# A change to a kernel

A Trainium2 kernel in raw Bass for eight cores. Each change is traced through the code before it is run; then its result is given, and at the end why.

## The inputs

From the reference program:

~~~python
D_MODEL = 2048
BATCH = 8
SEQ = 2048
DEPTH = 1
SSM_WIDTH = D_MODEL // 2
SSM_GROUP = 16
SSM_GROUPS = SSM_WIDTH // SSM_GROUP
SSM_STATE = 64
DT_MIN = 1e-3
DT_MAX = 1e-1
CONV_WIDTH = D_MODEL // 2
CONV_K = 3
D_FF = 5504
EPS = 1e-6
IN_COLS = SSM_WIDTH + 3 * CONV_WIDTH + 2 * D_MODEL
kernel_name = "hybrid_s5_shortconv_macaron_block"
def setup_inputs(seed: int = 0) -> dict:
    key = jax.random.key(seed)
    ks = jax.random.split(key, 32)
    f32 = jnp.float32
    D, F, W, CW, G, N, C = D_MODEL, D_FF, SSM_WIDTH, CONV_WIDTH, SSM_GROUPS, SSM_STATE, SSM_GROUP
    def nrm(k, shape, scale):
        return jax.random.normal(k, shape, f32) * scale
    def gain(k, n):
        return 1.0 + 0.02 * jax.random.normal(k, (n,), f32)
    return {
        "x": jax.random.normal(ks[0], (BATCH, SEQ, D), f32),
        "ffn1_norm": gain(ks[1], D),
        "ffn1_w_gate": nrm(ks[2], (D, F), D ** -0.5),
        "ffn1_w_up": nrm(ks[3], (D, F), D ** -0.5),
        "ffn1_w_down": nrm(ks[4], (F, D), F ** -0.5),
        "mix_norm": gain(ks[5], D),
        "w_in": nrm(ks[6], (D, IN_COLS), D ** -0.5),
        "ssm_lambda_re": -0.5 + 0.01 * jax.random.normal(ks[7], (G, N), f32),
        "ssm_lambda_im": math.pi * jnp.broadcast_to(jnp.arange(N, dtype=f32), (G, N))
                         + 0.01 * jax.random.normal(ks[8], (G, N), f32),
        "ssm_log_dt": jax.random.uniform(ks[9], (G,), f32, math.log(DT_MIN), math.log(DT_MAX)),
        "ssm_b_re": nrm(ks[10], (G, N, C), (2 * C) ** -0.5),
        "ssm_b_im": nrm(ks[11], (G, N, C), (2 * C) ** -0.5),
        "ssm_c_re": nrm(ks[12], (G, C, N), N ** -0.5),
        "ssm_c_im": nrm(ks[13], (G, C, N), N ** -0.5),
        "ssm_d": nrm(ks[14], (W,), 1.0),
        "ssm_w_glu": nrm(ks[15], (W, W), W ** -0.5),
        "ssm_b_glu": nrm(ks[16], (W,), 0.01),
        "ssm_w_out": nrm(ks[17], (W, D), W ** -0.5),
        "conv_w": nrm(ks[18], (CONV_K, CW), CONV_K ** -0.5),
        "conv_b": nrm(ks[19], (CW,), 0.01),
        "conv_w_out": nrm(ks[20], (CW, D), CW ** -0.5),
        "w_o": nrm(ks[21], (D, D), D ** -0.5),
        "ffn2_norm": gain(ks[22], D),
        "ffn2_w_gate": nrm(ks[23], (D, F), D ** -0.5),
        "ffn2_w_up": nrm(ks[24], (D, F), D ** -0.5),
        "ffn2_w_down": nrm(ks[25], (F, D), F ** -0.5),
        "final_norm": gain(ks[26], D),
    }
~~~

## The kernel

This version passes the check below. Parts that the changes do not touch are left out, as marked.

~~~python
import numpy as np
import concourse.bass as bass
import concourse.mybir as mybir
from concourse.bass_utils import run_bass_kernel_spmd
F32 = mybir.dt.float32
BF16 = mybir.dt.bfloat16
AF = mybir.ActivationFunctionType
ALU = mybir.AluOpType
D = 2048
S = 2048
ND = D // 128
FF = 5504
NF = FF // 128
CH = 1024
NCH = S // CH
L = 8
NM = CH // L
W = 1024
G = 64
TWO_PI = float(2 * np.pi)
MAGIC = 12582912.0
C_G1, C_GM, C_G2, C_CW, C_CB, C_SD, C_BG, C_SC2PI, C_GF = 0, 16, 32, 48, 72, 80, 88, 96, 97
WT = 2048
NB = 16
SWB = 4 * 192 + 4 * 128 + 4 * 256
SWI = 4 * 192
TBM = NM + 1
NSLOT = 6
I_R, I_INIT, I_LAST, I_COSL, I_SINL, I_T6, I_T7 = range(7)
LEAD = 3
NNB = 5
FGROUPS = ((0, 14), (14, 14), (28, 15))
HALF = 7
HROWS = ((0, 0), (1, 0), (0, 1), (1, 1))
DROWS = ((0, 0), (0, 1), (1, 0), (1, 1))
class Unit:
    def __init__(self, uid, kind, c, n, nk, loads, rows, info):
        self.uid, self.kind, self.c, self.n, self.nk, self.loads, self.rows, self.info = uid, kind, c, n, nk, loads, rows, info
        self.bank = {}
        self.seven = False
def work_order():
    steps, loads, side, units = [], [], [], []
# ... lines 43 to 45 left out
    def weight(*src):
        loads.append(src)
        return len(loads) - 1
    def tick(n=1):
        for _ in range(n):
            for g in list(side):
                try:
                    next(g)
                except StopIteration:
                    side.remove(g)
    def drain():
        while side:
            tick()
    def unit(kind, c, n, nk, srcs, rows, **info):
        u = Unit(len(units), kind, c, n, nk, [weight(*s) for s in srcs], rows, info)
        units.append(u)
        return u
    def part(u, k):
        u.bank[k] = rot["n"] % rot["banks"]
        rot["n"] += 1
        steps.append(("mm", u, k))
        steps.append(("ep", u, k))
    def whole(u, after=None):
        for k in range(4):
            part(u, k)
            tick()
    def finish(u):
        steps.append(("w", u, "P4"))
        steps.append(("c", u, "c12"))
        if u.kind == "gu":
            steps.append(("c", u, "m1"))
        else:
            steps.append(("c", u, "r21"))
        steps.append(("c", u, "c21"))
        if u.kind == "gu":
            steps.append(("c", u, "m0"))
            pair(u)
        late["unit"] = None
    def pair(u):
        if u.info.get("pair") is not None:
            steps.append(("at", u.info["s"], u.info["g"], u.info["pair"]))
    def stored(u, i):
        if u.kind == "dn":
            steps.append(("h_store", u, i))
            home[u.c, 2 * u.n + i] = (u.info["slot"], i, u.uid)
    def seven(u, nxt, first_done=False, early=None, ahead=None):
        u.seven = True
        u.info["set"] = late["n"] % 2
        late["n"] += 1
        p = late["unit"]
        if not first_done:
            steps.append(("w", u, "P1"))
            steps.append(("c", u, "t1"))
        if early is not None:
            early.info["set"] = late["n"] % 2
            steps.append(("w", early, "P1"))
            steps.append(("c", early, "t1"))
        if ahead is not None:
            ahead(0)
        if p is not None and p.kind == "dn":
            for q in ("r22", "c22", "x", "r12", "c12", "r21"):
                steps.append(("c", p, q))
            stored(p, 0)
        elif p is not None:
            steps.append(("c", p, "c12"))
            steps.append(("s", u, 3))
            steps.append(("c", p, "m1"))
            steps.append(("s", u, 4))
        tick()
        steps.append(("w", u, "P6"))
        steps.append(("c", u, "t2"))
        if p is not None:
            steps.append(("w", p, "P4"))
            steps.append(("c", p, "c21"))
            if p.kind == "gu":
                steps.append(("c", p, "m0"))
                pair(p)
        if ahead is not None:
            ahead(1)
        if p is not None:
            stored(p, 1)
        tick()
        if nxt is not None:
            steps.append(("s", nxt, 1))
        steps.append(("w", u, "P5"))
        steps.append(("c", u, "t5"))
        if nxt is not None:
            steps.append(("s", nxt, 2))
        tick()
        steps.append(("w", u, "P2"))
        if u.kind == "dn":
            if nxt is not None:
                steps.append(("s", nxt, 3))
                steps.append(("s", nxt, 4))
        else:
            steps.append(("c", u, "x"))
            if nxt is not None and nxt.info.get("first") and nxt.kind == "dn":
                steps.append(("s", nxt, 3))
                steps.append(("s", nxt, 4))
        steps.append(("w", u, "P7"))
        if u.kind != "dn":
            steps.append(("c", u, "c22"))
        tick()
        steps.append(("w", u, "P3"))
        late["unit"] = u
    def begin_seven(u):
        late["sums"].extend([("s", u, k) for k in (1, 2, 3, 4)])
        late["sums"] = None
    def norm_load(tag, c, d):
        steps.append(("a_load", tag, c, d, home.get((c, d))))
    def rows_load(tag, c, d):
        k = rot["nb"]
        rot["nb"] += 1
        steps.append(("n_load", tag, c, d, k, home.get((c, d))))
        return k
    def apply(tag, c, gcol):
        for d in range(NNB):
            norm_load(tag, c, d)
        yield
        yield
        for d in range(ND):
            steps.append(("n_apply", tag, d, gcol))
            if d + NNB < ND:
                norm_load(tag, c, d + NNB)
            if d >= 8 and tag in (1, 4, 5):
                steps.append(("ut", tag, d - 8))
            yield
            if d % 2:
                yield
    def first_sums(prepare):
        for _ in range(22):
            yield
        for _ in prepare:
            pass
        for j in range(8):
            steps.append(("ut", 0, j))
            yield
    def x_stat(c):
        ks = [rows_load("x%d" % c, c, d) for d in range(2)]
# ... lines 185 to 195 left out
    def final_rows():
        for d in range(ND):
            k = rows_load("f", 0, d)
            yield
            yield
            yield
            yield
            steps.append(("f_out", d, k))
            yield
            yield
# ... lines 206 to 233 left out
    def then(*gens):
        for g in gens:
            for _ in g:
                yield
    def rows_units(s, us, last, scale, src_x, nxt):
        for u in us:
            u.info.update(scale=scale, last=last, tag=s + 2, slot=(u.n if u.kind == "wo" else rot["h"]) % 3, final=last and s == 5)
            rot["h"] += 1
        ahead = nxt if nxt is not None else iter(())
        def load(u, i):
            steps.append(("h_load", u, i, None if src_x else home[u.c, 2 * u.n + i]))
        for u in us[:2]:
            load(u, 0)
            load(u, 1)
        for k, u in enumerate(us):
            for p in range(4):
                part(u, p)
                next(ahead, None)
                if p % 2:
                    i = p // 2
                    if not u.info["final"]:
                        steps.append(("h_store", u, i))
                        home[u.c, 2 * u.n + i] = (u.info["slot"], i, u.uid)
                    if last:
                        steps.append(("h_sq", u, i))
                    if k + 2 < len(us):
                        load(us[k + 2], i)
                tick()
                if k == len(us) - 1 and p == 1:
                    late["sums"] = []
                    steps.append(late["sums"])
        for _ in ahead:
            pass
    def rows_seven(s, us, src_x, nxt):
        for u in us:
            u.info.update(scale=0.5, last=False, tag=s + 2, slot=rot["h"] % 3, final=False)
            rot["h"] += 1
        def load(u, i):
            steps.append(("h_load", u, i, None if src_x else home[u.c, 2 * u.n + i]))
        load(us[0], 0)
        load(us[0], 1)
        for k, u in enumerate(us):
            n1 = us[k + 1] if k + 1 < len(us) else None
            seven(u, n1 or nxt, first_done=(k == 1), early=us[1] if k == 0 else None, ahead=None if n1 is None else (lambda i, n1=n1: load(n1, i)))
# ... lines 278 to 316 left out
    def mixer(s, c, nxt):
        todo = {}
        def at(u, *st):
            todo.setdefault(u, []).append(st)
# ... lines 321 to 347 left out
        if c + 1 < NCH:
            steps.append(("carry",))
        gates = []
        rot["banks"] = 6
        def gate(i):
            gates.append(unit("ga", c, i, 8, (("gate", 2 * i), ("gate", 2 * i + 1)), HROWS, s=s, end=(i == 15)))
        gate(0)
        for k in range(4):
            part(gates[0], k)
        for mp in range(4):
            w = weight("glu", mp)
            for q in range(2):
                for h in range(2):
                    steps.append(("glu", c, 2 * mp + q, h, w, q, 6 + rot["z"] % 2))
                    rot["z"] += 1
        woc = weight("oc", 0)
        for i in range(1, 17):
            if i < 16:
                gate(i)
                nwoc = weight("oc", i)
                for k in range(4):
                    part(gates[i], k)
            for h in range(2):
                for q in range(2):
                    steps.append(("zz", c, i - 1, h, q, woc, 6 + rot["z"] % 2))
                    rot["z"] += 1
                steps.append(("merge", c, i - 1, h))
            woc = nwoc
        ds = [unit("wo", c, p, 8, (("wo", 2 * p), ("wo", 2 * p + 1)), DROWS, first=(p == 0), s=s) for p in range(8)]
        rows_units(s, ds, True, 1.0, False, apply(*nxt))
    steps.append(("begin",))
    for d in range(ND):
        steps.append(("b_load", 0, d))
    for d in range(ND):
# ... lines 382 to 400 left out
    for st in steps:
        flat.extend(st if isinstance(st, list) else [st])
    return flat, loads, units
class Known:
    def __init__(self, before):
        self.before = before
        self.now = {}
        self.n = {}
    def add(self, name, step, key):
        self.n[name] = self.n.get(name, 0) + step
        assert (name, key) not in self.now, (name, key)
        self.now[name, key] = self.n[name]
        return step
    def val(self, name, key):
        return 1 if self.before is None else self.before[name, key]
def build():
    return build_pass(build_pass(None)[1])[0]
def build_pass(before):
    nc = bass.Bass("TRN2", target_bir_lowering=False)
    known = Known(before)
    ORDER, LOADS, UNITS = work_order()
    sem = {}
    def sm(name):
        if name not in sem:
            sem[name] = nc.alloc_semaphore(name=name)
        return sem[name]
    def one(name, *key):
        return known.add(name, 1, key)
    def dma(name, *key):
        return known.add(name, 16, key)
    def at(name, *key):
        return known.val(name, key)
    for name in ("pe", "act", "dve"):
        sm(name)
    def din(name, shape, dt=F32):
        return nc.dram_tensor(name, list(shape), dt, kind="ExternalInput").ap()
    def dscr(name, shape, dt):
        return nc.dram_tensor(name, list(shape), dt, kind="Internal").ap()
# ... lines 439 to 455 left out
    out = nc.dram_tensor("out", [NCH, D, CH], F32, kind="ExternalOutput").ap()
# ... lines 457 to 463 left out
    SBB = (nc.sbuf_base + 63) // 64 * 64
    SBE = nc.sbuf_usable_end
    nc.sbuf_tensor("fence", [128, SBE - SBB - 64], mybir.dt.uint8).__enter__()
    def size(shape, dt):
        n = 2 if dt == BF16 else 4
        for s_ in shape[1:]:
            n *= s_
        return (n + 31) // 32 * 32
    def buf(name, shape, dt, off):
        assert off % 32 == 0 and SBB + off + size(shape, dt) <= SBE, (name, off)
        return nc.alloc_sbuf_tensor_at(name, list(shape), dt, offset=SBB + off)
    class Heap:
        def __init__(self, off, end):
            self.off, self.end = off, end
        def __call__(self, name, shape, dt=F32):
            t = buf(name, shape, dt, self.off)
            self.off += size(shape, dt)
            assert self.off <= self.end, (name, self.off, self.end)
            return t
    pb = [nc.psum_tensor("pb%d" % i, [128, 512], F32).__enter__() for i in range(8)]
    O_U = 0
    O_UX = O_U + 32768
    O_RING = O_UX + 24576
    O_S = O_RING + NSLOT * 4096
    O_T = O_S + 12288
    O_C = O_T + 16384
# ... lines 490 to 498 left out
    O_R = const.off
    O_END = SBE - SBB
    uT = buf("uT", [128, ND, CH], BF16, O_U)
    ring = [buf("ring%d" % i, [128, WT], BF16, O_RING + 4096 * i) for i in range(NSLOT)]
    tmp = [buf("tmp%d" % k, [128, 512], F32, O_T + 2048 * k) for k in range(8)]
# ... lines 504 to 507 left out
    O_HB = O_R + 53248
# ... lines 509 to 519 left out
    TB = [mh("TB%d" % k, [128, 2, 4, TBM]) for k in range(2)]
    a1 = mh("a1_", [128, 4, NM])
    a2 = mh("a2_", [128, 4, NM])
    Z = [mh("Z%d" % k, [128, 4, TBM]) for k in range(2)]
    W1 = [mh("W1_%d" % k, [128, 4, NM], BF16) for k in range(2)]
    W2 = [mh("W2_%d" % k, [128, 4, NM], BF16) for k in range(2)]
    ysb = [mh("ysb%d" % k, [128, 4, NM]) for k in range(2)]
    yre = mh("yre", [128, CH])
    v32 = mh("v32", [128, CH])
    mv = Heap(mh.off, O_END)
    vst = [mv("vst%d" % k, [128, CH]) for k in range(2)]
    zt = buf("zt", [128, 10, NM], F32, mh.off)
    ms = Heap(O_S, O_T)
    vbf = [ms("vbf%d" % k, [128, CH], BF16) for k in range(2)]
    cacc = [ms("cacc%d" % k, [128, CH]) for k in range(2)]
    ya2 = buf("ya2", [128, 8, CH], BF16, O_R + 32768)
    mg = buf("mg", [128, 16, CH], BF16, O_R + 49152)
    hbM = [[buf("hbm%d%d" % (q, i), [128, CH], F32, O_R + 4096 * (2 * q + i)) for i in range(2)] for q in range(3)]
    sqM = buf("sqm", [128, CH], F32, O_R + 32768)
# ... lines 539 to 541 left out
    dt_, ld_, th, ph, t0, t1, t2, fre, fim = [hh(n + "_s", [128, G]) for n in ("dt", "ld", "th", "ph", "t0", "t1", "t2", "fre", "fim")]
# ... lines 543 to 545 left out
    CK = hh("CK", [128, G, 16])
# ... lines 547 to 570 left out
    def smv(i):
        return sml[:, i, :]
    def col(k):
        return vec[:, k:k + 1]
    def gsl(b):
        return slice(4 * b, 4 * b + 4)
    def hcols(h):
        return slice(512 * h, 512 * h + 512)
    def hrow(u, i):
        if u.info["final"] and 2 * u.n + i < 14:
            return hfin[2 * u.n + i]
        return hin(u, i)
    def hin(u, i):
        return (hbM if u.kind == "wo" else hbF)[u.info["slot"]][i]
    def hsem(u, i):
        return "%d%d" % (u.info["slot"], i)
    NBOF = {}
    for st in ORDER:
        if st[0] == "n_load":
            NBOF[st[4]] = nbF[st[4] % 2]
    UBY = {}
    for u in UNITS:
        UBY[u.kind, u.c, u.info["s"], u.info.get("g", 0), u.n] = u
    GU_END = {u.info["s"]: u for u in UNITS if u.kind in ("gu", "ga") and u.info["end"]}
    BEFORE, in_slot = {}, {}
    for u in UNITS:
        if u.kind in ("dn", "wo"):
            BEFORE[u.uid] = in_slot.get(u.info["slot"])
            in_slot[u.info["slot"]] = u
    CONV_END = {c: UBY["bb", c, 2 + c, 0, 3] for c in range(NCH)}
    ZRING = {}
    for st in ORDER:
# ... lines 603 to 606 left out
    FREED = dict(ZRING)
# ... lines 608 to 610 left out
    FIRST7 = {}
    for st in ORDER:
        if st[0] == "w":
            FIRST7.setdefault((st[1].kind, st[1].info["s"], st[1].info.get("g", 0), st[2]), st[1].uid)
    def gu_done(u):
        return ("w", u.uid, "P4") if u.seven else ("mm", u.uid, 3)
    def is_first(u, p):
        return FIRST7[u.kind, u.info["s"], u.info.get("g", 0), p] == u.uid
    def bank(u, p):
        return 3 * u.info["set"] + {"P1": 0, "P2": 0, "P6": 1, "P7": 1, "P4": 1, "P5": 2, "P3": 2}[p]
    def pe_program(e):
        bank_free = {}
        def wait_bank(k):
            if k in bank_free:
                e.wait_ge(sem[bank_free[k][0]], at(*bank_free[k]))
        def wait_weight(w):
            e.wait_ge(sm("ring%d" % (w % NSLOT)), 16 * (w // NSLOT + 1))
        def stat_mm(tag, h, b):
            wait_bank(b)
            e.matmul(pb[b][:], ones[:], acc[:, hcols(h)], start=True, stop=True).then_inc(sem["pe"], one("pe", "stat", tag, h))
            bank_free[b] = ("act", "root", tag, h)
        e.wait_ge(sem["dve"], at("dve", "cst"))
        for st in ORDER:
            k0 = st[0]
            if k0 == "mm":
# ... lines 636 to 650 left out
                elif u.kind == "dn":
                    nk = u.info["nf"]
                    if u.info["first"] and k == 0:
                        f0 = FGROUPS[u.info["g"]][0]
                        for ul in UNITS:
                            if ul.kind == "gu" and ul.info["s"] == u.info["s"] and ul.info["end"] and f0 <= ul.n < f0 + nk:
                                e.wait_ge(sem["dve"], at("dve", "mul", ul.uid, 0 if ul.seven else 1))
                    rhs = act
                else:
                    if u.info["first"] and k == 0:
                        e.wait_ge(sem["dve"], at("dve", "merge", u.c, 15, 1))
                    rhs = mg
                for kc in range(nk):
                    ins = e.matmul(pb[b][:], ring[wn % NSLOT][:, kc * 128:(kc + 1) * 128], rhs[:, kc, hcols(h)], start=(kc == 0), stop=(kc == nk - 1))
                ins.then_inc(sem["pe"], one("pe", "mm", u.uid, k))
                on_act = {"gu": i == 0, "v": True, "cv": i == 0, "bb": False, "ga": True, "dn": False, "wo": False}[u.kind]
                bank_free[b] = ("act" if on_act else "dve", "ep", u.uid, k)
            elif k0 == "w":
# ... lines 669 to 675 left out
                left = {"P1": row[0], "P2": row[0][:, half], "P3": sums[2], "P4": row[1][:, half], "P5": sums[0], "P6": sums[1], "P7": row[1]}[p]
                wait_bank(bk)
                if p == "P1":
                    wait_weight(u.loads[0])
                elif p == "P4":
                    wait_weight(u.loads[1])
                elif p in ("P3", "P5", "P6", "P7"):
                    e.wait_ge(sem["dve"], at("dve", "s", u.uid, {"P3": 4, "P5": 1, "P6": 2, "P7": 3}[p]))
                if u.kind == "dn" and is_first(u, p):
                    if p == "P1":
# ... lines 686 to 688 left out
                        e.wait_ge(sem["dve"], at("dve", "at", s, u.info["g"], HALF - 1))
                elif u.kind == "gu" and is_first(u, p) and (u.info["g"] == 0 or (s == 0 and u.info["g"] == 1)):
                    if p == "P1" and s:
                        e.wait_ge(sem["dve"], at("dve", "n_apply", s, ND - 1))
                    elif p == "P6":
                        e.wait_ge(sem["dve"], at("dve", "ut", s, 7))
                for kc in range(kh):
                    rhs = {"P1": full[:, kc, lo], "P2": full[:, kh + kc, lo], "P3": full[:, kh + kc, hi], "P4": t4_[:, kc, :], "P5": t1_[:, kc, :], "P6": t2_[:, kc, :], "P7": full[:, kc, hi]}[p]
                    ins = e.matmul(pb[bk][:], left[:, kc * 128:(kc + 1) * 128], rhs, start=(kc == 0 and p not in ("P2", "P4")), stop=(kc == kh - 1), skip_group_check=(p in ("P2", "P4")))
                ins.then_inc(sem["pe"], one("pe", "w", u.uid, p))
                reader = {"P1": "t1", "P2": "x", "P6": "t2", "P7": "c22", "P4": "c21", "P5": "t5", "P3": "c12"}[p]
                bank_free[bk] = ("act" if p == "P1" or (p == "P2" and u.kind == "gu") else "dve", "c", u.uid, reader)
            elif k0 == "b_stat":
                h = st[1]
                e.wait_ge(sem["dve"], at("dve", "b_acc", h))
                stat_mm(0, h, 6 + h)
            elif k0 in ("stat", "t_stat"):
                tag = 7 if k0 == "t_stat" else st[1]
# ... lines 707 to 781 left out
    def act_program(e):
        def root(tag, h, b):
            e.wait_ge(sem["pe"], at("pe", "stat", tag, h))
            e.activation(out=rstd[:, hcols(h)], in_=pb[b][:], func=AF.Sqrt, scale=1.0 / D, bias=cst[:, 0:1]).then_inc(sem["act"], one("act", "root", tag, h))
        def square(tag, d, src, sq):
            if d == 0:
                if tag:
                    e.wait_ge(sem["pe"], at("pe", "stat", tag - 1, 1))
                e.activation(out=acc[:], in_=src[:], func=AF.Square).then_inc(sem["act"], one("act", "sq", tag, d))
            else:
                if d > 1:
                    e.wait_ge(sem["dve"], at("dve", "acc", tag, d - 1))
                e.activation(out=sq[:], in_=src[:], func=AF.Square).then_inc(sem["act"], one("act", "sq", tag, d))
        e.wait_ge(sm("vec"), at("vec"))
        e.wait_ge(sem["dve"], at("dve", "cst"))
        tcount = {}
        for st in ORDER:
            k0 = st[0]
            if k0 == "ep":
                _, u, k = st
                i, h = u.rows[k]
                if u.kind == "gu" and i == 0:
                    t = SGT[u.uid, h]
                    e.wait_ge(sem["pe"], at("pe", "mm", u.uid, k))
                    if t in tcount:
                        e.wait_ge(sem["dve"], at(*tcount[t]))
                    elif u.uid < 6:
                        e.wait_ge(sem["dve"], at("dve", "b_acc", 1))
                    e.activation(out=tmp[t][:], in_=pb[u.bank[k]][:], func=AF.Silu).then_inc(sem["act"], one("act", "ep", u.uid, k))
                    tcount[t] = ("dve", "mul", u.uid, h)
                elif u.kind == "v":
                    e.wait_ge(sem["pe"], at("pe", "mm", u.uid, k))
                    if h == 0 and u.n:
                        e.wait_ge(sm("vst%d" % i), at("vst%d" % i, u.c, 2 * u.n - 2 + i))
                        e.wait_ge(sem["dve"], at("dve", "vbf", u.c, 2 * u.n - 2 + i))
                    elif h == 0:
                        e.wait_ge(sem["dve"], at("dve", "acc", u.info["s"] + 1, ND - 1))
                        for q in range(3):
                            for r in range(2):
                                nm = "hs%d%d" % (q, r)
                                e.wait_ge(sm(nm), at(nm, *HS_END[u.info["s"] - 1][q, r]))
                    e.activation(out=vst[i][:, hcols(h)], in_=pb[u.bank[k]][:], func=AF.Copy).then_inc(sem["act"], one("act", "ep", u.uid, k))
                elif u.kind == "cv":
                    if i == 0:
                        t = SGT[u.uid, h]
                        e.wait_ge(sem["pe"], at("pe", "mm", u.uid, k))
                        if t in tcount:
                            e.wait_ge(sem["dve"], at(*tcount[t]))
                        e.activation(out=tmp[t][:], in_=pb[u.bank[k]][:], func=AF.Copy).then_inc(sem["act"], one("act", "ep", u.uid, k))
                        tcount[t] = ("dve", "ep", u.uid, k + 1)
                    elif h == 1:
                        cb, c = u.n, u.c
                        e.wait_ge(sem["dve"], at("dve", "ep", u.uid, 3))
                        if c == 0:
                            e.wait_ge(sem["dve"], at("dve", "ztpad", cb))
                        else:
                            e.activation(out=zt[:, 0:2, 0], in_=zcar[:, cb, :], func=AF.Copy).then_inc(sem["act"], one("act", "zc_in", c, cb))
                        e.activation(out=zt[:, 0:2, 1:NM], in_=zt[:, L:L + 2, 0:NM - 1], func=AF.Copy).then_inc(sem["act"], one("act", "z_pad", c, cb))
                        if c + 1 < NCH:
                            e.activation(out=zcar[:, cb, :], in_=zt[:, L:L + 2, NM - 1], func=AF.Copy).then_inc(sem["act"], one("act", "zc_out", c, cb))
                        if cb >= 2:
                            ub = UBY["bb", c, u.info["s"], 0, cb // 2 - 1]
                            e.wait_ge(sem["dve"], at("dve", "ep", ub.uid, 3))
                        zf = zt[:].rearrange("p a b -> p (a b)")
                        e.activation(out=cacc[cb % 2][:], in_=zf[:, 2 * NM:10 * NM], func=AF.Identity, scale=col(C_CW + 16 + cb), bias=col(C_CB + cb)).then_inc(sem["act"], one("act", "cacc", c, cb))
                elif u.kind == "ga":
                    t = 4 * (u.n % 2) + 2 * i + h
                    e.wait_ge(sem["pe"], at("pe", "mm", u.uid, k))
                    if u.n >= 2:
                        e.wait_ge(sem["dve"], at("dve", "merge", u.c, u.n - 2, h))
                    elif t in tcount:
                        e.wait_ge(sem["dve"], at(*tcount[t]))
                    e.activation(out=tmp[t][:], in_=pb[u.bank[k]][:], func=AF.Sigmoid).then_inc(sem["act"], one("act", "ep", u.uid, k))
                    tcount[t] = ("dve", "merge", u.c, u.n, h)
            elif k0 == "c":
                _, u, q = st
                z = u.info["set"]
                if q == "t1":
                    e.wait_ge(sem["pe"], at("pe", "w", u.uid, "P1"))
                    if z in tcount:
                        e.wait_ge(sem["dve"], at(*tcount[z]))
                    e.activation(out=tmp[z][:], in_=pb[bank(u, "P1")][:], func=AF.Copy).then_inc(sem["act"], one("act", "c", u.uid, "t1"))
                    tcount[z] = ("dve", "c", u.uid, "t2")
                    tcount[2 + z] = ("dve", "c", u.uid, "c21" if u.kind == "gu" else "r21")
                    tcount[4] = ("dve", "c", u.uid, "c12" if u.kind == "gu" else "r12")
                elif q == "x" and u.kind == "gu":
                    e.wait_ge(sem["pe"], at("pe", "w", u.uid, "P2"))
                    if 5 in tcount:
                        e.wait_ge(sem["dve"], at(*tcount[5]))
                    e.activation(out=tmp[5][:], in_=pb[bank(u, "P2")][:], func=AF.Silu).then_inc(sem["act"], one("act", "c", u.uid, "x"))
                    tcount[5] = ("dve", "c", u.uid, "m0")
                elif q == "c12" and u.kind == "gu":
                    e.wait_ge(sem["dve"], at("dve", "c", u.uid, "c12"))
                    e.activation(out=tmp[6][:], in_=tmp[6][:], func=AF.Silu).then_inc(sem["act"], one("act", "c", u.uid, "sg1"))
                    tcount[6] = ("dve", "c", u.uid, "m1")
                    tcount[7] = ("dve", "c", u.uid, "m0")
            elif k0 == "h_sq":
                _, u, i = st
                d = 2 * u.n + i
                e.wait_ge(sem["dve"], at("dve", "ep", u.uid, 2 * i + 1))
                square(u.info["tag"], d, hrow(u, i), sqM if u.kind == "wo" else sqF)
            elif k0 == "x_sq":
# ... lines 884 to 886 left out
            elif k0 == "b_sq":
# ... lines 888 to 891 left out
                else:
                    n = 15 * h + d - 1
                    if n >= 4:
                        e.wait_ge(sem["dve"], at("dve", "b_add", n - 4))
                    e.activation(out=tmp[n % 4][:], in_=xs[d][:, hcols(h)], func=AF.Square).then_inc(sem["act"], one("act", "b_sq", h, d))
            elif k0 == "b_stat":
                root(0, st[1], 6 + st[1])
# ... lines 899 to 981 left out
    def dve_program(e):
        def prev(*key):
            e.wait_ge(sem["dve"], at("dve", *key))
        def tt(out_, a, b, op, *key):
            return e.tensor_tensor(out=out_, in0=a, in1=b, op=op).then_inc(sem["dve"], one("dve", *key))
        def ts(out_, a, s1, s2, op0, op1, *key):
            return e.tensor_scalar(out=out_, in0=a, scalar1=s1, scalar2=s2, op0=op0, op1=op1).then_inc(sem["dve"], one("dve", *key))
        def recip(tag):
            for h in range(2):
                e.wait_ge(sem["act"], at("act", "root", tag, h))
                e.reciprocal(out=rstd[:, hcols(h)], in_=rstd[:, hcols(h)]).then_inc(sem["dve"], one("dve", "rstd", tag, h))
        def add_square(tag, d, sq):
            if d == 0:
                known.now["dve", ("acc", tag, 0)] = known.n["dve"]
                return
            e.wait_ge(sem["act"], at("act", "sq", tag, d))
            if d > 1:
                prev("acc", tag, d - 1)
            tt(acc[:], acc[:], sq[:], ALU.add, "acc", tag, d)
# ... lines 1001 to 1003 left out
        for st in ORDER:
            k0 = st[0]
            if k0 == "ep":
# ... lines 1007 to 1019 left out
                elif u.kind in ("dn", "wo"):
                    hl = "hl" + hsem(u, i)
                    e.wait_ge(sem["pe"], at("pe", "mm", u.uid, k))
                    e.wait_ge(sm(hl), at(hl, u.uid))
                    e.scalar_tensor_tensor(out=hrow(u, i)[:, hcols(h)], in0=pv[:], scalar=u.info["scale"], in1=hin(u, i)[:, hcols(h)], op0=ALU.mult, op1=ALU.add).then_inc(sem["dve"], one("dve", "ep", u.uid, k))
                elif u.kind == "v":
                    if h == 1:
                        cb = 2 * u.n + i
                        e.wait_ge(sem["act"], at("act", "ep", u.uid, k))
                        if u.n:
                            e.wait_ge(sm("vbf%d" % i), at("vbf%d" % i, u.c, cb - 2))
                        elif i == 0:
                            for q in range(3):
                                for r in range(2):
                                    nm = "hs%d%d" % (q, r)
                                    e.wait_ge(sm(nm), at(nm, *HS_END[u.info["s"] - 1][q, r]))
                        e.tensor_copy(out=vbf[i][:], in_=vst[i][:]).then_inc(sem["dve"], one("dve", "vbf", u.c, cb))
                elif u.kind == "cv" and i == 1:
                    c, cb = u.c, u.n
                    e.wait_ge(sem["pe"], at("pe", "mm", u.uid, k))
                    e.wait_ge(sem["act"], at("act", "ep", u.uid, k - 1))
                    if h == 0 and cb:
                        prev("cv0", c, cb - 1)
                    elif h == 0:
                        for q in range(2):
                            e.wait_ge(sm("vst%d" % q), at("vst%d" % q, c, 6 + q))
                            e.wait_ge(sm("vbf%d" % q), at("vbf%d" % q, c, 6 + q))
                    zd = zt[:, 2 + 4 * h:6 + 4 * h, :].rearrange("p a b -> p (a b)")
                    tt(zd, pv[:], tmp[SGT[u.uid, h]][:], ALU.mult, "ep", u.uid, k)
# ... lines 1049 to 1058 left out
                elif u.kind == "bb":
                    cb = 2 * u.n + i
                    e.wait_ge(sem["pe"], at("pe", "mm", u.uid, k))
                    prev("cv0", u.c, cb)
                    tt(yb[:, cb, hcols(h)], pv[:], cacc[cb % 2][:, hcols(h)], ALU.mult, "ep", u.uid, k)
            elif k0 == "s":
                _, u, q = st
                kh = u.info.get("nf", 16) // 2
                a11, a12 = [ring[u.loads[0] % NSLOT][:, r * kh * 128:(r + 1) * kh * 128] for r in range(2)]
                a21, a22 = [ring[u.loads[1] % NSLOT][:, r * kh * 128:(r + 1) * kh * 128] for r in range(2)]
                s1, s2, s4 = [t[:, 0:kh * 128] for t in wS[u.info["set"]]]
                if q == 1:
                    for i in range(2):
                        e.wait_ge(sm("ring%d" % (u.loads[i] % NSLOT)), 16 * (u.loads[i] // NSLOT + 1))
                    if u.info["s"] == 0 and u.info["g"] == 1 and u.kind == "gu" and u.info["pos"] == 0:
                        e.wait_ge(sm("Osb1"), at("Osb1", NB - 1))
                        for k in range(2):
                            e.wait_ge(sm("tq%d" % k), at("tq%d" % k, NB - 2 + k))
                    if u.info["before"] is not None:
# ... lines 1078 to 1087 left out
            elif k0 in ("at", "ut"):
# ... lines 1089 to 1100 left out
                        ul = UBY["gu", GC[st[1]], st[1], st[2], FGROUPS[st[2]][0] + p]
                        prev("mul", ul.uid, 0)
                        prev("mul", ul.uid, 1)
                tt(t1_[:, j, :], b12, b11, ALU.subtract, k0 + "1", *key)
                prev(k0 + "1", *key)
                tt(t2_[:, j, :], b22, t1_[:, j, :], ALU.subtract, k0 + "2", *key)
                tt(b12, b22, b12, ALU.subtract, k0 + "3", *key)
                prev(k0 + "2", *key)
                tt(t4_[:, j, :], b21, t2_[:, j, :], ALU.subtract, k0, *key)
            elif k0 == "c":
                _, u, q = st
                z = u.info["set"]
                t1_, t2_, t5_, sg0, g1, cc = tmp[z], tmp[2 + z], tmp[4], tmp[5], tmp[6], tmp[7]
                prod = {"t2": "P6", "t5": "P5", "x": "P2", "c22": "P7", "c12": "P3", "c21": "P4"}.get(q)
                if prod is not None and not (q == "x" and u.kind == "gu"):
                    e.wait_ge(sem["pe"], at("pe", "w", u.uid, prod))
                    pv = pb[bank(u, prod)]
                if q == "t2":
                    e.wait_ge(sem["act"], at("act", "c", u.uid, "t1"))
                    tt(t2_[:], pv[:], t1_[:], ALU.add, "c", u.uid, "t2")
                elif q == "t5":
                    prev("c", u.uid, "t2")
                    tt(t5_[:], pv[:], t2_[:], ALU.add, "c", u.uid, "t5")
                elif q == "t1":
                    pass
                elif u.kind == "gu":
                    pos = u.info["pos"]
                    if q == "c22":
                        prev("c", u.uid, "t5")
                        tt(cc[:], pv[:], t5_[:], ALU.add, "c", u.uid, "c22")
                    elif q == "c12":
                        prev("c", u.uid, "t5")
# ... lines 1133 to 1266 left out
                tt(ya2[:, m, hcols(h)], ya[:, m, hcols(h)], tmp[4 + (2 * m + h) % 4][:], ALU.mult, "glumul", c, m, h)
            elif k0 == "zz":
                _, c, i, h, q, wn, b = st
                ug = UBY["ga", c, 2 + c, 0, i]
                t = tmp[4 * (i % 2) + 2 * q + h]
                e.wait_ge(sem["pe"], at("pe", "zz", c, i, h, q))
                e.wait_ge(sem["act"], at("act", "ep", ug.uid, ug.rows.index((q, h))))
                tt(t[:], pb[b][:], t[:], ALU.mult, "zz", c, i, h, q)
            elif k0 == "merge":
                _, c, i, h = st
                prev("zz", c, i, h, 1)
                k = 4 * (i % 2) + h
                tt(mg[:, i, hcols(h)], tmp[k][:], tmp[k + 2][:], ALU.add, "merge", c, i, h)
# ... lines 1280 to 1430 left out
        def wait_home(where):
            q, i, uid = where
            nm = "hs%d%d" % (q, i)
            e.wait_ge(sm(nm), at(nm, uid))
        for st in ORDER:
# ... lines 1436 to 1621 left out
    SGT = {}
    k = 0
    for u in UNITS:
        if u.kind in ("gu", "cv") and not u.seven:
# ... lines 1626 to 1628 left out
    GC = {u.info["s"]: u.c for u in UNITS}
    in_set = {}
    for st in ORDER:
# ... lines 1632 to 1634 left out
    HS_END, MIXU = {}, {}
    for u in UNITS:
        if u.kind in ("dn", "wo") and u.info["last"]:
# ... lines 1638 to 1650 left out
    def cols(v, n):
        return np.ascontiguousarray(np.asarray(v, f32).reshape(n, 128).T)
    def tilesA(w, m=128):
        k, n = w.shape
        return np.ascontiguousarray(w.reshape(k // 128, 128, n // m, m).transpose(2, 1, 0, 3).reshape(n // m, 128, (k // 128) * m))
# ... lines 1656 to 1711 left out
_NC_CACHE = {}
# ... lines 1713 to 1725 left out
def kernel(**inputs):
    return run(inputs, 8).astype(np.float32)
~~~

## The check

Each version is built for the chip and then run in the instruction-level simulator with its race detector on. The run must end, and the outputs must be finite and agree with the reference within bounds. A version can fail by a data race, a semaphore race, a deadlock, NaN or inf, wrong values, a read of memory that it has not written, or a refusal by the build. The simulator fills memory that was never written with NaN and refuses most reads of bytes that still belong to an earlier tile. The race detector takes semaphore waits and drains, with what follows from them, as order. Queue order serves between TensorE's matmuls and transposes, except in the row-tile case below; on another engine it does not order a compute instruction's write after an earlier compute instruction's read, whatever the distance. It also counts as data races, when nothing orders them, two engines on one PSUM bank and 32-partition quadrant, reads included; two matmuls from different row tiles of one tiling mode into one bank and quadrant; and two Pool instructions in which different Q7 cores both read or both write the same 16 partitions, the cores being counted from each operand's start partition. A wait on an engine's compute instruction covers its earlier compute instructions. Most reads of SBUF or PSUM bytes last written under another tensor's name are refused, padding included.

## Change 1, to the kernel above

~~~diff
--- before.py
+++ after.py
@@ -74,8 +74,6 @@
         steps.append(("c", u, "c12"))
         if u.kind == "gu":
             steps.append(("c", u, "m1"))
-        else:
-            steps.append(("c", u, "r21"))
         steps.append(("c", u, "c21"))
         if u.kind == "gu":
             steps.append(("c", u, "m0"))
@@ -109,7 +107,8 @@
         elif p is not None:
             steps.append(("c", p, "c12"))
             steps.append(("s", u, 3))
-            steps.append(("c", p, "m1"))
+            if p.kind == "gu":
+                steps.append(("c", p, "m1"))
             steps.append(("s", u, 4))
         tick()
         steps.append(("w", u, "P6"))
@@ -167,7 +166,7 @@
             steps.append(("n_apply", tag, d, gcol))
             if d + NNB < ND:
                 norm_load(tag, c, d + NNB)
-            if d >= 8 and tag in (1, 4, 5):
+            if d >= 8:
                 steps.append(("ut", tag, d - 8))
             yield
             if d % 2:
@@ -351,27 +350,39 @@
         rot["banks"] = 6
         def gate(i):
             gates.append(unit("ga", c, i, 8, (("gate", 2 * i), ("gate", 2 * i + 1)), HROWS, s=s, end=(i == 15)))
+        def sums(u, ks):
+            for k in ks:
+                steps.append(("s", u, k))
         gate(0)
-        for k in range(4):
-            part(gates[0], k)
+        sums(gates[0], (1, 2, 3, 4))
+        for j in range(8):
+            steps.append(("ut3", s, j))
+        seven(gates[0], None)
+        finish(gates[0])
         for mp in range(4):
             w = weight("glu", mp)
             for q in range(2):
                 for h in range(2):
                     steps.append(("glu", c, 2 * mp + q, h, w, q, 6 + rot["z"] % 2))
                     rot["z"] += 1
+        gate(1)
+        sums(gates[1], (1, 2, 3, 4))
         woc = weight("oc", 0)
         for i in range(1, 17):
             if i < 16:
-                gate(i)
+                if i < 15:
+                    gate(i + 1)
                 nwoc = weight("oc", i)
-                for k in range(4):
-                    part(gates[i], k)
+                seven(gates[i], None)
+            else:
+                finish(gates[15])
             for h in range(2):
                 for q in range(2):
                     steps.append(("zz", c, i - 1, h, q, woc, 6 + rot["z"] % 2))
                     rot["z"] += 1
                 steps.append(("merge", c, i - 1, h))
+                if i < 15:
+                    sums(gates[i + 1], (h + 1,))
             woc = nwoc
         ds = [unit("wo", c, p, 8, (("wo", 2 * p), ("wo", 2 * p + 1)), DROWS, first=(p == 0), s=s) for p in range(8)]
         rows_units(s, ds, True, 1.0, False, apply(*nxt))
@@ -529,6 +540,7 @@
     mv = Heap(mh.off, O_END)
     vst = [mv("vst%d" % k, [128, CH]) for k in range(2)]
     zt = buf("zt", [128, 10, NM], F32, mh.off)
+    ex = [buf("ex%d" % k, [128, 512], F32, O_R + 81920 + 2048 * k) for k in range(4)]
     ms = Heap(O_S, O_T)
     vbf = [ms("vbf%d" % k, [128, CH], BF16) for k in range(2)]
     cacc = [ms("cacc%d" % k, [128, CH]) for k in range(2)]
@@ -614,6 +626,8 @@
             FIRST7.setdefault((st[1].kind, st[1].info["s"], st[1].info.get("g", 0), st[2]), st[1].uid)
     def gu_done(u):
         return ("w", u.uid, "P4") if u.seven else ("mm", u.uid, 3)
+    def gate_tile(u, i, h):
+        return 4 * (u.n % 2) + 2 * i + h
     def is_first(u, p):
         return FIRST7[u.kind, u.info["s"], u.info.get("g", 0), p] == u.uid
     def bank(u, p):
@@ -692,12 +706,17 @@
                         e.wait_ge(sem["dve"], at("dve", "n_apply", s, ND - 1))
                     elif p == "P6":
                         e.wait_ge(sem["dve"], at("dve", "ut", s, 7))
+                elif u.kind == "ga" and is_first(u, p):
+                    if p == "P6":
+                        e.wait_ge(sem["dve"], at("dve", "ut", s, 7))
+                    elif p == "P7":
+                        e.wait_ge(sem["dve"], at("dve", "ut3", s, 7))
                 for kc in range(kh):
                     rhs = {"P1": full[:, kc, lo], "P2": full[:, kh + kc, lo], "P3": full[:, kh + kc, hi], "P4": t4_[:, kc, :], "P5": t1_[:, kc, :], "P6": t2_[:, kc, :], "P7": full[:, kc, hi]}[p]
                     ins = e.matmul(pb[bk][:], left[:, kc * 128:(kc + 1) * 128], rhs, start=(kc == 0 and p not in ("P2", "P4")), stop=(kc == kh - 1), skip_group_check=(p in ("P2", "P4")))
                 ins.then_inc(sem["pe"], one("pe", "w", u.uid, p))
                 reader = {"P1": "t1", "P2": "x", "P6": "t2", "P7": "c22", "P4": "c21", "P5": "t5", "P3": "c12"}[p]
-                bank_free[bk] = ("act" if p == "P1" or (p == "P2" and u.kind == "gu") else "dve", "c", u.uid, reader)
+                bank_free[bk] = ("act" if p == "P1" or (p == "P2" and u.kind != "dn") else "dve", "c", u.uid, reader)
             elif k0 == "b_stat":
                 h = st[1]
                 e.wait_ge(sem["dve"], at("dve", "b_acc", h))
@@ -844,19 +863,29 @@
                             e.wait_ge(sem["dve"], at("dve", "ep", ub.uid, 3))
                         zf = zt[:].rearrange("p a b -> p (a b)")
                         e.activation(out=cacc[cb % 2][:], in_=zf[:, 2 * NM:10 * NM], func=AF.Identity, scale=col(C_CW + 16 + cb), bias=col(C_CB + cb)).then_inc(sem["act"], one("act", "cacc", c, cb))
-                elif u.kind == "ga":
-                    t = 4 * (u.n % 2) + 2 * i + h
-                    e.wait_ge(sem["pe"], at("pe", "mm", u.uid, k))
-                    if u.n >= 2:
-                        e.wait_ge(sem["dve"], at("dve", "merge", u.c, u.n - 2, h))
-                    elif t in tcount:
-                        e.wait_ge(sem["dve"], at(*tcount[t]))
-                    e.activation(out=tmp[t][:], in_=pb[u.bank[k]][:], func=AF.Sigmoid).then_inc(sem["act"], one("act", "ep", u.uid, k))
-                    tcount[t] = ("dve", "merge", u.c, u.n, h)
             elif k0 == "c":
                 _, u, q = st
                 z = u.info["set"]
-                if q == "t1":
+                if u.kind == "ga":
+                    if q == "t1":
+                        e.wait_ge(sem["pe"], at("pe", "w", u.uid, "P1"))
+                        e.wait_ge(sem["dve"], at(*tcount["ex", u.c]) if u.n else at("dve", "cv0", u.c, 7))
+                        e.activation(out=ex[0][:], in_=pb[bank(u, "P1")][:], func=AF.Copy).then_inc(sem["act"], one("act", "c", u.uid, "t1"))
+                        tcount["ex", u.c] = ("dve", "c", u.uid, "t2")
+                    elif q == "x":
+                        t = gate_tile(u, 0, 0)
+                        e.wait_ge(sem["pe"], at("pe", "w", u.uid, "P2"))
+                        if t in tcount:
+                            e.wait_ge(sem["dve"], at(*tcount[t]))
+                        e.activation(out=tmp[t][:], in_=pb[bank(u, "P2")][:], func=AF.Sigmoid).then_inc(sem["act"], one("act", "c", u.uid, "x"))
+                        for i in range(2):
+                            for h in range(2):
+                                tcount[gate_tile(u, i, h)] = ("dve", "merge", u.c, u.n, h)
+                    elif q in ("c12", "c21", "c22"):
+                        t = tmp[gate_tile(u, int(q[1]) - 1, int(q[2]) - 1)]
+                        e.wait_ge(sem["dve"], at("dve", "c", u.uid, q))
+                        e.activation(out=t[:], in_=t[:], func=AF.Sigmoid).then_inc(sem["act"], one("act", "c", u.uid, "s" + q))
+                elif q == "t1":
                     e.wait_ge(sem["pe"], at("pe", "w", u.uid, "P1"))
                     if z in tcount:
                         e.wait_ge(sem["dve"], at(*tcount[z]))
@@ -1068,6 +1097,9 @@
                 a21, a22 = [ring[u.loads[1] % NSLOT][:, r * kh * 128:(r + 1) * kh * 128] for r in range(2)]
                 s1, s2, s4 = [t[:, 0:kh * 128] for t in wS[u.info["set"]]]
                 if q == 1:
+                    if u.kind == "ga" and u.n < 2:
+                        for i in range(2):
+                            e.wait_ge(sm("vbf%d" % i), at("vbf%d" % i, u.c, 6 + i))
                     for i in range(2):
                         e.wait_ge(sm("ring%d" % (u.loads[i] % NSLOT)), 16 * (u.loads[i] // NSLOT + 1))
                     if u.info["s"] == 0 and u.info["g"] == 1 and u.kind == "gu" and u.info["pos"] == 0:
@@ -1104,15 +1136,23 @@
                 tt(t1_[:, j, :], b12, b11, ALU.subtract, k0 + "1", *key)
                 prev(k0 + "1", *key)
                 tt(t2_[:, j, :], b22, t1_[:, j, :], ALU.subtract, k0 + "2", *key)
-                tt(b12, b22, b12, ALU.subtract, k0 + "3", *key)
+                if k0 == "at" or st[1] not in (2, 3):
+                    tt(b12, b22, b12, ALU.subtract, k0 + "3", *key)
                 prev(k0 + "2", *key)
                 tt(t4_[:, j, :], b21, t2_[:, j, :], ALU.subtract, k0, *key)
+            elif k0 == "ut3":
+                _, s, j = st
+                if j == 0:
+                    e.wait_ge(sem["pe"], at("pe", "mm", CONV_END[s - 2].uid, 3))
+                tt(uT[:, j, 512:1024], uT[:, 8 + j, 512:1024], uT[:, j, 512:1024], ALU.subtract, "ut3", s, j)
             elif k0 == "c":
                 _, u, q = st
                 z = u.info["set"]
                 t1_, t2_, t5_, sg0, g1, cc = tmp[z], tmp[2 + z], tmp[4], tmp[5], tmp[6], tmp[7]
+                if u.kind == "ga":
+                    t1_, t2_, t5_ = ex[0], ex[1 + z], ex[3]
                 prod = {"t2": "P6", "t5": "P5", "x": "P2", "c22": "P7", "c12": "P3", "c21": "P4"}.get(q)
-                if prod is not None and not (q == "x" and u.kind == "gu"):
+                if prod is not None and not (q == "x" and u.kind != "dn"):
                     e.wait_ge(sem["pe"], at("pe", "w", u.uid, prod))
                     pv = pb[bank(u, prod)]
                 if q == "t2":
@@ -1123,6 +1163,11 @@
                     tt(t5_[:], pv[:], t2_[:], ALU.add, "c", u.uid, "t5")
                 elif q == "t1":
                     pass
+                elif u.kind == "ga":
+                    if q != "x":
+                        t = tmp[gate_tile(u, int(q[1]) - 1, int(q[2]) - 1)]
+                        prev("c", u.uid, "t2" if q == "c21" else "t5")
+                        tt(t[:], pv[:], (t2_ if q == "c21" else t5_)[:], ALU.add, "c", u.uid, q)
                 elif u.kind == "gu":
                     pos = u.info["pos"]
                     if q == "c22":
@@ -1270,7 +1315,7 @@
                 ug = UBY["ga", c, 2 + c, 0, i]
                 t = tmp[4 * (i % 2) + 2 * q + h]
                 e.wait_ge(sem["pe"], at("pe", "zz", c, i, h, q))
-                e.wait_ge(sem["act"], at("act", "ep", ug.uid, ug.rows.index((q, h))))
+                e.wait_ge(sem["act"], at("act", "c", ug.uid, (("x", "sc12"), ("sc21", "sc22"))[q][h]))
                 tt(t[:], pb[b][:], t[:], ALU.mult, "zz", c, i, h, q)
             elif k0 == "merge":
                 _, c, i, h = st
~~~

### Trace

1. Hunks in order.
   - `finish`: drops `r21` for kinds other than gu.
   - `seven`: guards `m1` with `p.kind == "gu"`.
   - `apply`: emits `ut` for every tag, which writes the three uT sum blocks for s=2,3.
   - mixer: gates go through `seven`, with `sums`, `ut3` and a one-gate lookahead in the ring.
   - New `ex[0..3]` at O_R+81920, 4×2048 bytes.
   - `gate_tile` helper.
   - PE: first-use waits for ga on P6 and P7; the P2 reader becomes ACT.
   - ACT: ga `ep` removed; `t1`, `x` and in-place Sigmoids `sc12`, `sc21`, `sc22` added.
   - DVE: a `vbf` wait before sums, conditional `ut…3`, the `ut3` step, ga `t2`, `t5` and `c..` paths, and a new wait in `zz`.

2. Step lists. With `late["unit"]` None, gate 0 gets s1–s4 from `sums`, then `seven`, then `finish` (P4, c12, c21). Gate 1 gets s1–s4 and p is None again. Gate 2 gets s1 and s2 in the i=1 loop (h+1 = 1, 2) and s3, s4 from the `p is not None` branch of `seven(gates[2])`. Gate 15 gets s1 and s2 at i=14 and the rest in its own seven. Could a key be added twice and trip `assert (name, key) not in self.now`? Each gate receives 1, 2, 3, 4 once. `finish(gates[15])` at i=16 precedes `zz(15)`. Counts hold.

3. Dropped `r21`. Would a dn unit lose it? `finish` never emits `r22`, `x` or `r12`, which the dn branch of `seven` emits, so it could not complete a dn unit before the change either. The callers in ffn are left out.

4. Key clash: `k0 + "3"` for `ut` also makes `("ut3", tag, j)`. It is skipped for `st[1] in (2, 3)`, and the new step uses s=2,3 only. No duplicate.

5. uT overwrite. `ut3` puts b22−b12 into `uT[:, j, 512:1024]`, which is what ut's third operation did. Conv products need the raw values; `ut3` at j=0 waits for `("pe","mm",CONV_END[s-2].uid,3)`, the last bb unit. Where the v and cv units stand is in left-out mixer lines; PE completes matmuls in program order, as the Trainium skill's TensorE page states, so PE readers before that matmul are covered. Could `ut` on DVE still be reading b12 (j=7)? `prev("ut1", 2, 7)` follows that read. PE P7 waits for `ut3` j=7 and P6 for `ut` j=7; P5 and P4 come later on PE.

6. Sum blocks reused: ut of tag 3 rewrites them during mixer 0's wo phase. `GU_END` includes ga with `end`, and `gu_done` now returns P4, the last product of gate 15, since `finish` issues it after P3. The wait of `n_apply` that uses it is in left-out lines.

7. PSUM. Sets give banks 0–2 and 3–5; glu and zz use 6 and 7. P2 accumulates on P1 after `wait_bank` on `t1` (ACT). P4 accumulates on P7 after `c22`. For ga, `x` is read on ACT and DVE skips it by `u.kind != "dn"`, matching `bank_free`. Algebra: c11 = P1+P2; t2 = P1+P6; t5 = t2+P5; c22 = t5+P7; c12 = t5+P3; c21 = t2+(P7+P4). The DVE code adds `t2_` for c21 and `t5_` otherwise. Each add has one PSUM input, so the operands are legal.

8. ex hazards.
   - `ex[0]`: ACT waits for the previous gate's `t2`.
   - `ex[1+z]`: can t2(u) overwrite what c21(u−2) reads? t1(u)'s wait on DVE is for t2(u−1), which precedes c21(u−2), so that wait by itself is insufficient. But t2(u) waits for P6(u), whose bank 3z+1 waits for `("dve","c",u-2,"c21")`. Closed. Gate 1 after gate 0 uses the other z.
   - `ex[3]`: t5(u+1) has `prev(t2)`; t2(u+1) is issued after c12(u) and c22(u), so the wait covers both reads.

9. Address of ex: mg ends at 49152+32768 = 81920, so they abut. zt and vst at `mh.off` may overlap. The first t1 waits for `cv0(c,7)`; the cv path had waited for the vst DMAs before writing zt. The start of mh is left out; its printed tail is 8256+4096+4160+4096+4096+8192 = 32896 bytes. If it ended above 81920, v32 would share bytes with ex, and that cannot be formed. The region end is equally unformed.

10. tmp tiles on DVE. c22 and c12 wait `t5`, c21 waits `t2`. Tile reuse is by gate n−2: its merge is issued in iteration n−1, before the sevens of gate n, so t2(n) and t5(n) come after it on DVE and their waits cover its reads. The first tiles follow the cv reads (0–3) and `glumul` (4–7), again DVE work before t2. ACT `x` keeps the `tcount` wait, and sets all four entries to merge. `zz` waits `x`, `sc12`, `sc21`, `sc22` for (0,0), (0,1), (1,0), (1,1), and the tiles 2i+h agree.

11. wS over vbf and cacc: 2·3·8·128·2 = 12288 bytes fills O_S exactly, as do vbf 4096 plus cacc 8192. DMA reads of vbf: closed by the new `vbf` wait for n<2. DVE reads of `cacc` in bb's `ep`: is a DVE write by s1 ordered after them? The Trainium skill's VectorE page warns that queue position is no visibility fence. If gate 0 has set 1, s1 may lie in cacc; a DVE self-wait before gate 0's s1 that counts bb 3's read or a later DVE compute instruction closes it. The SSM steps there and lines 1078–1087 are left out. With set 0, s1 and s2 would lie in vbf if the three blocks are in order, and this would not arise. Open, not shown. Mixer 1's vbf and cacc rewrites follow ACT waits on later PE products.

12. Ring deadlock? At i=1 the last six loads are g1 (2), oc0, g2 (2), oc1: six slots. The i=2 loads g3 (2) need g1's slots, the second freed by P4(g1) inside `seven(g2)`, before sums(g3) and its P1. oc2 needs oc0, used by zz(0). In the middle the same pattern repeats with period three loads. Gate 1's loads replace gate 0's, freed at `finish`, ahead of glu. No cycle.

13. Cross-engine cycle? ACT does t1(u) then c12(p). t1(u) needs P1(u); c12(p) on DVE needs P3(p), already ahead on PE. P6 waits s2, P7 waits s3, and s3 follows c12(p) on DVE. zz(p) waits sc22(p), issued in seven(p). No cycle.

14. Stale keys: ga `ep` and `mm` no longer exist. The printed uses in `zz` and `bank_free` are replaced; `gu_done` branches on `seven`. `u.info.get("nf",16)` gives kh=8, and `u.info["g"]` is not reached since s is not 0.

15. Weighing: no certain fault in the printed lines. The riskiest new access is the t2 write to `ex[1+z]`, closed by the P6 bank wait on `c21`. The remainder is the unseen DVE order before gate 0's s1 over cacc, and ex against the mh tail; either would be a data race. Forecast: it passes.

Verdict before the run: it passes the check (chance of passing: 69 in 100).

### Result

The version passed the check. It also gave the right result on a Trainium2 chip.

## Why change 1 passed

A near version deadlocked:

~~~text
DeadlockException: Deadlock detected!
simulate(): machine quiescent with 5 timeline(s) still parked — deadlock:
  Core 0: PL waits for PE, PE waits for PL.
  Core 0: PL is stuck at I-42487 (EventSemaphore, just before kernel.py:1666): pe (Sem100) is 994 and must be >= 997. PE I-11462 (Matmult, kernel.py:716) would add 1, but comes 8 instructions after I-11454, where PE is stuck; 1408 more instructions would add to it.
  Core 0: PE is stuck at I-11454 (EventSemaphore, just before kernel.py:716): ring3 (Sem107) is 816 and must be >= 832. PL I-42488 (DMACopy, kernel.py:1666) would add 16, but comes 1 instruction after I-42487, where PL is stuck; 71 more instructions would add to it.
[cut]
~~~

From that version to this one:

~~~diff
--- before.py
+++ after.py
@@ -355,5 +355,4 @@
                 steps.append(("s", u, k))
         gate(0)
-        gate(1)
         sums(gates[0], (1, 2, 3, 4))
         for j in range(8):
@@ -367,5 +366,6 @@
                     steps.append(("glu", c, 2 * mp + q, h, w, q, 6 + rot["z"] % 2))
                     rot["z"] += 1
-            sums(gates[1], (mp + 1,))
+        gate(1)
+        sums(gates[1], (1, 2, 3, 4))
         woc = weight("oc", 0)
         for i in range(1, 17):
~~~

The easiest place to break is the six-slot weight ring, `NSLOT = 6`, because `seven` defers a gate's last product. In `seven(gates[2])` TensorE runs P1 of gate 2, then P6 of gate 2, and only then P4 of gate 1, the last product that reads gate 1's second weight.

What holds is the position of `gate(1)` after the glu loop. The loads then run g0, g0, glu0 to glu3, g1, g1, oc0, g2, g2. The first g2 load is six after glu1 and the second six after glu2, and both glu weights are consumed before P1 of gate 2. Gate 1's slots go to gate 3, whose P1 comes after P4 of gate 1.

The near version called `gate(1)` directly after `gate(0)`: g0, g0, g1, g1, glu0 to glu3, oc0, g2. Its first g2 load takes the slot of gate 1's second weight. The message fits: PE waits on ring3, 816 against 832, one load short, and PL waits for pe 997 at 994. By the step order, the three missing counts are P1 and P6 of gate 2 and P4 of gate 1. The stuck wait stands 8 instructions before the next increment, and P1 has `kh` = 8 matmuls. The deciding rule, slot reuse after the previous reader, shows in the message, where the copy that would raise ring3 waits on pe; the code that issues the loads is left out.

The trace in hindsight. The forecast was right. Step 12 decided it: its last six loads at i=1, and gate 1's loads replacing gate 0's, hold only because the glu weights are loaded between gates 0 and 1, and the near version undoes that. The release of gate 1's second slot by P4 inside the next `seven` is the same in both versions. Step 15 ranked the `ex[1+z]` write as riskier; the line it cites closes that.



The result settles the open doubts of steps 9 and 11 as far as the check goes: no race over `ex`, the mh tail or `cacc` was reported, and the build found room. Steps 4 (the `key` shape), 6 (what `nxt` holds), 10 (SGT tiles 0–3) and 11 (layout of `wS`) rested partly on left-out lines.

To carry over. When a change makes a unit's last product run after the next unit's first, list the weight loads in order and check, for each, that the load NSLOT places earlier has its last reader before the new load's first reader, on TensorE or VectorE, in the step order.
